# A change to a kernel

A Trainium2 kernel in Tile. Each change is traced through the code before it is run; then its result is given, and at the end why.

## The inputs

From the reference program:

~~~python
D_MODEL = 1024
BATCH = 1
SEQ = 512
DEPTH = 2
GRID_W = 64
CTX_LEN = 256
ROPE_THETA = 10000.0
NORM_EPS = 1e-6
NEG_INF = -1e30
BLOCK = 128
WINDOW = 128
A_HEADS = 8
A_KV_HEADS = 2
A_HEAD_DIM = 64
B_HEADS = 4
B_QK_DIM = 64
B_V_DIM = 2 * B_QK_DIM
A_Q_W = A_HEADS * A_HEAD_DIM
A_KV_W = A_KV_HEADS * A_HEAD_DIM
B_QK_W = B_HEADS * 2 * B_QK_DIM
B_V_W = B_HEADS * B_V_DIM
AB_Q_W = A_Q_W + B_QK_W
AB_IN_W = AB_Q_W + 2 * A_KV_W + B_QK_W + B_V_W
AB_OUT_W = A_Q_W + B_V_W
C_HEADS = 16
C_Q_LORA = 384
C_KV_LORA = 256
C_NOPE = 64
C_ROPE = 32
C_V = 64
C_IN_W = C_Q_LORA + C_KV_LORA + C_ROPE
C_OUT_W = C_HEADS * C_V
FFN_HIDDEN = ((8 * D_MODEL + 3 * 256 - 1) // (3 * 256)) * 256
N_EVEN = (DEPTH + 1) // 2
N_ODD = DEPTH // 2
F32 = jnp.float32
kernel_name = 'hybrid_dit_swa_diff_mla_prefix'
_drawn_inputs = setup_inputs
def setup_inputs(seed: int = 0) -> dict:
    key = jax.random.key(seed)
    ks = jax.random.split(key, 20)
    def nrm(k, shape, scale):
        return jax.random.normal(k, shape, F32) * scale
    d = D_MODEL
    return {
        'x': nrm(ks[0], (BATCH, SEQ, d), 1.0),
        'c': nrm(ks[1], (BATCH, d), 1.0),
        'ctx': nrm(ks[2], (BATCH, CTX_LEN, d), 1.0),
        'c_ctx': nrm(ks[3], (d,), 1.0),
        'ada_w': nrm(ks[4], (DEPTH, d, 6 * d), 0.5 * d ** -0.5),
        'ada_b': nrm(ks[5], (DEPTH, 6 * d), 0.01),
        'norm_g': 1.0 + nrm(ks[6], (DEPTH, 4, d), 0.05),
        'ffn_w13': nrm(ks[7], (DEPTH, d, 2 * FFN_HIDDEN), d ** -0.5),
        'ffn_w2': nrm(ks[8], (DEPTH, FFN_HIDDEN, d), FFN_HIDDEN ** -0.5),
        'ab_w_in': nrm(ks[9], (N_EVEN, d, AB_IN_W), d ** -0.5),
        'ab_w_out': nrm(ks[10], (N_EVEN, AB_OUT_W, d), AB_OUT_W ** -0.5),
        'ab_sink': nrm(ks[11], (N_EVEN, A_HEADS), 0.5),
        'diff_lambda': nrm(ks[12], (N_EVEN, 4, B_QK_DIM), 0.1),
        'diff_subln_g': 1.0 + nrm(ks[13], (N_EVEN, B_V_DIM), 0.05),
        'mla_w_in': nrm(ks[14], (N_ODD, d, C_IN_W), d ** -0.5),
        'mla_q_norm_g': 1.0 + nrm(ks[15], (N_ODD, C_Q_LORA), 0.05),
        'mla_kv_norm_g': 1.0 + nrm(ks[16], (N_ODD, C_KV_LORA), 0.05),
        'mla_wq_b': nrm(ks[17], (N_ODD, C_Q_LORA, C_HEADS * (C_NOPE + C_ROPE)), C_Q_LORA ** -0.5),
        'mla_wkv_b': nrm(ks[18], (N_ODD, C_KV_LORA, C_HEADS * (C_NOPE + C_V)), C_KV_LORA ** -0.5),
        'mla_w_out': nrm(ks[19], (N_ODD, C_OUT_W, d), C_OUT_W ** -0.5),
    }
def setup_inputs(seed=0):
    import zlib
    import numpy as np
    out = dict(_drawn_inputs(seed))
    spreads = {}
    factors = {'ab_sink': 55.296,
     'diff_lambda': 3.827,
     'diff_subln_g': 3.257,
     'mla_q_norm_g': 8.0,
     'mla_kv_norm_g': 3.924}
    for name, (base, spread) in spreads.items():
        noise = np.random.default_rng([zlib.crc32(name.encode()), seed]).standard_normal(out[name].shape)
        drawn = base * np.exp(spread * noise) if base else spread * noise
        out[name] = jnp.asarray(drawn.astype(out[name].dtype))
    for name, factor in factors.items():
        out[name] = (out[name] * factor).astype(out[name].dtype)
    return out
~~~

## The kernel

This version passes the check below.

~~~python
from contextlib import ExitStack
import numpy as np
import concourse.bass as bass
import concourse.tile as tile
from concourse import mybir
F32 = mybir.dt.float32
F32R = mybir.dt.float32r
BF16 = mybir.dt.bfloat16
AF = mybir.ActivationFunctionType
ALU = mybir.AluOpType
AX = mybir.AxisListType
PSUM = bass.MemoryType.PSUM
DRAM = bass.MemoryType.DRAM
P = 128
D = 1024
NK = D // P
NX = 512
NC = 256
NT = NX + NC
HID = 2816
NF = HID // P
CHUNKS = (4, 4, 4, 4, 2, 4)
EPS = 1e-6
LAM0 = 0.2
MLA_SCALE = 96 ** -0.5
def pack_cols(inp):
    parts, at, off = [], {}, 0
    def put(name, a):
        nonlocal off
        a = np.ascontiguousarray(a).reshape(P, -1)
        at[name] = (off, a.shape[1])
        off += a.shape[1]
        parts.append(a)
    def fp(v):
        return v.reshape(-1, P).T
    cc = np.stack([inp["c"][0], inp["c_ctx"]], axis=-1)
    put("cc", cc.reshape(NK, P, 2).transpose(1, 0, 2))
    put("ada_b", inp["ada_b"].reshape(2, 48, P).transpose(2, 0, 1))
    put("norm_g", inp["norm_g"].reshape(2, 4, NK, P).transpose(3, 0, 1, 2))
    put("subg", inp["diff_subln_g"][0].reshape(P, 1))
    put("qg", fp(inp["mla_q_norm_g"][0]))
    put("kvg", fp(inp["mla_kv_norm_g"][0]))
    return np.concatenate(parts, axis=1), at
def pack_weights(inp):
    parts, at, off = [], {}, 0
    def put(name, w):
        nonlocal off
        n, m = w.shape
        a = w.reshape(n // P, P, m).transpose(1, 0, 2).reshape(P, -1)
        at[name] = (off, a.shape[1])
        off += a.size
        parts.append(a.reshape(-1))
    w = inp["ab_w_in"][0]
    put("k0", w[:, 1024:1152])
    for i in range(4):
        put(f"k{i + 1}", w[:, 1280 + 128 * i:1408 + 128 * i])
    v = np.concatenate([w[:, 1152:1280], w[:, 1792:2304]], axis=1)
    for i in range(4):
        put(f"va{i}", v[256 * i:256 * i + 256, 0:384])
    for i in range(2):
        put(f"vb{i}", v[512 * i:512 * i + 512, 384:640])
    for i in range(8):
        put(f"q{i}", w[:, 128 * i:128 * i + 128])
    for l in range(2):
        w13 = inp["ffn_w13"][l]
        for f in range(NF):
            put(f"g{l}_{f}", w13[:, 128 * f:128 * f + 128])
            put(f"u{l}_{f}", w13[:, HID + 128 * f:HID + 128 * f + 128])
    w = inp["mla_w_in"][0]
    for i, (a, b) in enumerate(((0, 3), (3, 6), (6, 8))):
        put(f"mkv{i}", w[128 * a:128 * b, 384:672])
    for i in range(4):
        put(f"mq{i}", w[256 * i:256 * i + 256, 0:384])
    wq = inp["mla_wq_b"][0].reshape(384, 16, 96)
    wkv = inp["mla_wkv_b"][0].reshape(256, 16, 128)
    for i in range(8):
        put(f"qn{i}", wq[:, 2 * i:2 * i + 2, 0:64].reshape(384, 128))
        put(f"kn{i}", wkv[:, 2 * i:2 * i + 2, 0:64].reshape(256, 128))
    for i in range(4):
        put(f"qr{i}", wq[:, 4 * i:4 * i + 4, 64:96].reshape(384, 128))
        put(f"kv{i}", wkv[:, 4 * i:4 * i + 4, 64:128].reshape(256, 256))
    return np.concatenate(parts), at
def rope_tables():
    out = []
    t = np.arange(NX)
    for rot, scale in ((64, 1.0), (64, 0.125), (32, 1.0), (32, MLA_SCALE)):
        ax = rot // 2
        inv = (np.float32(10000.0) ** (-np.arange(0, ax, 2, dtype=np.float32) / np.float32(ax))).astype(np.float32)
        d = np.arange(P) % rot
        j = d % ax
        pos = np.where((d // ax)[:, None] == 0, (t // 64)[None], (t % 64)[None]).astype(np.float32)
        ang = (pos * inv[j % (ax // 2)][:, None]).astype(np.float32).astype(np.float64)
        sgn = np.where(j < ax // 2, -1.0, 1.0)[:, None]
        out += [np.cos(ang) * scale, np.sin(ang) * sgn * scale]
    return np.stack(out, axis=1).astype(np.float32)
def build(tc, d, cat, wat):
    nc = tc.nc
    top = ExitStack()
    def pool(stack, name, bufs=1, side="left", **kw):
        return stack.enter_context(tc.tile_pool(name=name, bufs=bufs, side=side, reuse_waits="tile", **kw))
    def psum(stack, name):
        return stack.enter_context(tc.tile_pool(name=name, bufs=1, space=PSUM, reuse_waits="tile"))
    def sub(out, a, hi):
        nc.vector.tensor_sub(out, a, hi.bitcast(F32))
    def scale_by(out, a, s):
        nc.gpsimd.tensor_scalar(out, a, s, 1.0, op0=ALU.mult, op1=ALU.mult)
    def move(out, in_):
        nc.sync.dma_start(out.bitcast(F32), in_.bitcast(F32))
    cst = pool(top, "cst")
    tiny = pool(top, "tiny", bufs=12)
    wst = pool(top, "wst", bufs=4)
    dram = top.enter_context(tc.tile_pool(name="dram", bufs=1, space=DRAM))
    def ctile(shape, name, dt=F32):
        return cst.tile(shape, dt, tag=name, name=name)
    def small(n=1):
        return tiny.tile([P, 4], F32, tag="tiny", name="tiny")[:, 0:n]
    ncol = d["cols"].shape[1]
    cols = ctile([P, ncol], "cols")
    nc.sync.dma_start(cols, d["cols"])
    def col(name):
        a, n = cat[name]
        return cols[:, a:a + n]
    ident = ctile([P, P], "ident")
    nc.gpsimd.memset(ident, 0.0)
    nc.gpsimd.affine_select(out=ident, in_=ident, compare_op=ALU.not_equal, fill=1.0, base=0,
                            pattern=[[-1, P]], channel_multiplier=1)
    identb = ctile([P, P], "identb", BF16)
    nc.vector.tensor_copy(identb, ident)
    mleft = ctile([P, P], "mleft", BF16)
    nc.gpsimd.memset(mleft, 0.0)
    nc.gpsimd.affine_select(out=mleft, in_=mleft, compare_op=ALU.is_ge, fill=-1e30, base=0,
                            pattern=[[1, P]], channel_multiplier=-1)
    mright = ctile([P, P], "mright", BF16)
    nc.gpsimd.memset(mright, 0.0)
    nc.gpsimd.affine_select(out=mright, in_=mright, compare_op=ALU.is_ge, fill=-1e30, base=0,
                            pattern=[[-1, P]], channel_multiplier=1)
    junk = ctile([P, D], "junk", BF16)
    nhalf = ctile([P, 1], "nhalf")
    nc.gpsimd.memset(nhalf, -0.5)
    ones = ctile([P, 1], "ones")
    nc.gpsimd.memset(ones, 1.0)
    sink = ctile([P, 8], "sink")
    nc.sync.dma_start(sink, d["ab_sink"].to_broadcast([P, 8]))
    g08 = ctile([P, 1], "g08")
    nc.vector.tensor_scalar(g08, col("subg"), 1.0 - LAM0, None, op0=ALU.mult)
    scst = ctile([P, NK, 32], "scst")
    nc.gpsimd.memset(scst, 0.0)
    nc.scalar.activation(scst[:, :, 0:2], col("cc").rearrange("p (k s) -> p k s", s=2), AF.Silu)
    mods = [ctile([P, 48, 2], f"mod{l}") for l in range(2)]
    amod = [[ctile([P, NK, 2], f"amod{l}{i}") for i in range(2)] for l in range(2)]
    ggc = [[ctile([P, NK, 2], f"ggc{l}{i}") for i in range(2)] for l in range(2)]
    ng = col("norm_g").rearrange("p (l i k) -> p l i k", l=2, i=4)
    adab = col("ada_b").rearrange("p (l n) -> p l n", l=2)
    def load(src, width):
        st = wst.tile([P, 1024], F32, tag="wst", name="wst")
        nc.sync.dma_start(st[:, 0:width], src)
        return st[:, 0:width]
    def split(wp, st):
        width = st.shape[1]
        h = wp.tile([P, width], F32R, tag="wh", name="wh")
        l = wp.tile([P, width], F32R, tag="wl", name="wl")
        nc.scalar.copy(h, st)
        sub(l, st, h)
        return h, l
    def unit(wp, name):
        off, width = wat[name]
        return split(wp, load(d["wpk"][off:off + P * width].rearrange("(p w) -> p w", p=P), width))
    def mm3(terms, outs, n):
        for k in range(n):
            sh, sl = terms(k)
            for i, (s, m) in enumerate(((sh, 0), (sh, 1), (sl, 0))):
                for ps, mov in outs:
                    nc.tensor.matmul(ps, s, mov(k)[m], start=(k == 0 and i == 0), stop=(k == n - 1 and i == 2))
    def ada_round(l, r, ps, tmp, tag="nt"):
        acc = ps.tile([P, 512], F32, tag=tag, name="ada")
        for k in range(NK):
            st = [load(d["ada_w"][l, k * P:(k + 1) * P, 2048 * r + 1024 * h:2048 * r + 1024 * h + 1024], 1024)
                  for h in range(2)]
            for q in range(4):
                nc.tensor.matmul(acc[32 * q:32 * q + 32, :], scst[:, k, :], st[q // 2][:, 512 * (q % 2):512 * (q % 2) + 512],
                                 start=(k == 0), stop=(k == NK - 1), tile_position=(0, 32 * q))
            yield
        sb = tmp.tile([P, 512], F32, tag="adasb", name="adasb", bufs=1)
        nc.vector.tensor_copy(sb, acc)
        tp = ps.tile([P, 512], F32, tag=tag, name="adat")
        for b in range(4):
            nc.tensor.transpose(tp[:, P * b:P * b + P], sb[:, P * b:P * b + P], ident)
        src = tp.rearrange("p (b q r) -> p q b r", b=4, q=4)[:, :, :, 0:2]
        dst = mods[l][:, 16 * r:16 * r + 16, :].rearrange("p (q b) s -> p q b s", q=4)
        bias = adab[:, l, 16 * r:16 * r + 16].rearrange("p (q b) -> p q b", q=4)
        nc.vector.tensor_add(dst, src, bias.unsqueeze(3).to_broadcast([P, 4, 4, 2]))
        def mk(out, chunk, gi, one):
            g = ng[:, l, gi, :].unsqueeze(2).to_broadcast([P, NK, 2])
            nc.vector.scalar_tensor_tensor(out, mods[l][:, 8 * chunk:8 * chunk + 8, :], one, g,
                                           op0=ALU.add, op1=ALU.mult)
        if r == 0:
            mk(amod[l][0], 1, 0, 1.0)
        elif r == 1:
            mk(ggc[l][0], 2, 1, 0.0)
        else:
            mk(amod[l][1], 4, 2, 1.0)
            mk(ggc[l][1], 5, 3, 0.0)
        yield
    def ada_rounds(l, rs, ps, tmp):
        for r in rs:
            yield from ada_round(l, r, ps, tmp)
    def steps(gen, n):
        for _ in range(n):
            if next(gen, gen) is gen:
                break
    def gate_rows(l, i, s, ps, dst):
        for j in range(2):
            tp = ps.tile([P, 512], F32, tag="nt", name="ggt")
            for b in range(4):
                nc.tensor.transpose(tp[:, P * b:P * b + P], ggc[l][i][:, 4 * j + b, s:s + 1].to_broadcast([P, P]), ident)
            nc.scalar.copy(dst[:, 512 * j:512 * j + 512], tp)
    def rstd(ss):
        r = small()
        nc.gpsimd.tensor_scalar(r, ss, EPS, None, op0=ALU.add)
        nc.gpsimd.tensor_tensor(r, r, nhalf, op=ALU.pow)
        return r
    def mean_sq(src, width, junk):
        ss = small()
        nc.scalar.activation(junk, src, AF.Square, scale=float(width) ** -0.5, accum_out=ss)
        return ss
    def transpose_mod(xn, l, i, s, hT, c0, tmp, ps):
        for j in range(2):
            tp = ps.tile([P, 512], F32, tag="nt", name="ntp")
            for b in range(4):
                nc.tensor.transpose(tp[:, P * b:P * b + P], xn[:, P * (4 * j + b):P * (4 * j + b) + P], ident)
            h = tmp.tile([P, 4, P], F32, tag="hf", name="hf")
            a = amod[l][i][:, 4 * j:4 * j + 4, s].unsqueeze(2).to_broadcast([P, 4, P])
            b = mods[l][:, 24 * i + 4 * j:24 * i + 4 * j + 4, s].unsqueeze(2).to_broadcast([P, 4, P])
            nc.vector.tensor_mul(h, tp.rearrange("p (k t) -> p k t", k=4), a)
            nc.gpsimd.tensor_add(h, h, b)
            oh = hT[0][:, 4 * j:4 * j + 4, c0:c0 + P]
            nc.scalar.copy(oh, h)
            sub(hT[1][:, 4 * j:4 * j + 4, c0:c0 + P], h, oh)
    def norm_mod(xt, xn, l, i, s, hT, c0, tmp, ps):
        nc.scalar.mul(xn, xt, rstd(mean_sq(xt, D, junk)))
        transpose_mod(xn, l, i, s, hT, c0, tmp, ps)
    def residual(y, xt, gg, t):
        r = rstd(mean_sq(y, D, junk))
        nc.vector.scalar_tensor_tensor(t, y, r, gg, op0=ALU.mult, op1=ALU.mult)
        nc.gpsimd.tensor_add(xt, xt, t)
    xd = [[dram.tile([P, D], F32, tag=f"xd{i}_{t}", name=f"xd{i}_{t}") for t in range(6)] for i in range(3)]
    def x_in(t):
        return d["x"][P * t:P * t + P, :] if t < 4 else d["ctx"][P * (t - 4):P * (t - 4) + P, :]
    def swap_mask(q):
        return [i ^ q for i in range(32)]
    def rope(ps, dst, cos, sin, q, tmp, rows=P):
        sh = tmp.tile([P, NX], F32, tag="ropesh", name="ropesh")[0:rows]
        nc.vector.stream_shuffle(sh, ps, swap_mask(q))
        nc.vector.tensor_mul(dst, ps, cos)
        nc.gpsimd.tensor_mul(sh, sh, sin)
        nc.vector.tensor_add(dst, dst, sh)
    def halves(hT):
        def x(k):
            return hT[0][:, k, 0:NX], hT[1][:, k, 0:NX]
        def c(k):
            return hT[0][:, k, NX:NT], hT[1][:, k, NX:NT]
        return x, c
    def ktiles(hl, w=P):
        return lambda k: (hl[0][:, w * k:w * k + w], hl[1][:, w * k:w * k + w])
    def make_hT(pl, n=NT):
        return [pl.tile([P, NK, n], F32R, tag=f"hT{i}", name=f"hT{i}") for i in range(2)]
    s_l0 = ExitStack()
    qo = pool(s_l0, "qo")
    QO = qo.tile([P, 8, NT], F32, tag="QO", name="QO")
    s_kv = ExitStack()
    s_p1 = ExitStack()
    hp = pool(s_p1, "hT_a", side="right")
    hT = make_hT(hp)
    s_n = ExitStack()
    tn = pool(s_n, "tn", bufs=3, side="right")
    psn = psum(s_n, "psn")
    smn = lambda: None
    with s_n:
        class PS:
            def __init__(self, pl, bufs):
                self.pl, self.bufs = pl, bufs
            def tile(self, shape, dt, tag, name):
                return self.pl.tile(shape, dt, tag=tag, name=name, bufs=self.bufs[tag])
        psn_ = PS(psn, {"nt": 4, "ada": 2})
        xT = tn.tile([P, NK, NT], F32, tag="xT", name="xT", bufs=1)
        xts = []
        for t in range(6):
            xt = tn.tile([P, D], F32, tag="xt", name="xt", bufs=6)
            nc.sync.dma_start(xt, x_in(t))
            xts.append(xt)
        for _ in ada_round(0, 0, psn_, tn, "ada"):
            pass
        for t, xt in enumerate(xts):
            nc.scalar.mul(xt, xt, rstd(mean_sq(xt, D, junk)))
            for j in range(2):
                tp = psn_.tile([P, 512], F32, tag="nt", name="ntp")
                for b in range(4):
                    nc.tensor.transpose(tp[:, P * b:P * b + P], xt[:, P * (4 * j + b):P * (4 * j + b) + P], ident)
                nc.vector.tensor_copy(xT[:, 4 * j:4 * j + 4, P * t:P * t + P], tp.rearrange("p (k t) -> p k t", k=4))
        for k in range(NK):
            for s, c0, c1 in ((0, 0, NX), (1, NX, NT)):
                nc.gpsimd.tensor_scalar(xT[:, k, c0:c1], xT[:, k, c0:c1], amod[0][0][:, k, s:s + 1], mods[0][:, k, s:s + 1],
                                        op0=ALU.mult, op1=ALU.add)
            nc.scalar.copy(hT[0][:, k, :], xT[:, k, :])
            sub(hT[1][:, k, :], xT[:, k, :], hT[0][:, k, :])
    wp = pool(s_p1, "w_a", bufs=4, side="right")
    tp1 = pool(s_p1, "t_a", bufs=2, side="right")
    ps1 = PS(psum(s_p1, "ps_a"), {"big": 2, "sm": 2, "nt": 2})
    kvp = pool(s_kv, "kv")
    KS = kvp.tile([P, 10, NT], F32R, tag="KS", name="KS")
    VA = kvp.tile([P, 6, 2, 2, 64], F32R, tag="VA", name="VA")
    VB = kvp.tile([P, 2, 6, 512], F32R, tag="VB", name="VB")
    tabs = tp1.tile([P, 4, NX], F32, tag="tabs", name="tabs", bufs=1)
    nc.sync.dma_start(tabs, d["tabs"][:, 0:4, :])
    ada = ada_rounds(0, (1, 2), ps1, tp1)
    def feat(name, wpl, src, ps, n=NK):
        steps(ada, 1)
        w = unit(wpl, name)
        big = ps.tile([P, 1024], F32, tag="big", name="fps")
        x, c = halves(src)
        mm3(ktiles(w), [(big[:, 0:NX], x), (big[:, NX:NT], c)], n)
        return big
    for i in range(5):
        big = feat(f"k{i}", wp, hT, ps1)
        r = tp1.tile([P, NT], F32, tag="kr", name="kr")
        rope(big[:, 0:NX], r[:, 0:NX], tabs[:, 0, :], tabs[:, 1, :], 16, tp1)
        nc.scalar.copy(r[:, NX:NT], big[:, NX:NT])
        ka, kb = KS[:, 2 * i, :], KS[:, 2 * i + 1, :]
        nc.scalar.copy(ka[0:64], r[0:64])
        nc.scalar.copy(kb[64:128], r[64:128])
        sub(ka[64:128], r[0:64], ka[0:64])
        sub(kb[0:64], r[64:128], kb[64:128])
    def tok(t, src, slabs, width, n=NK):
        per = [s[0].shape[1] // width for s in slabs]
        idx = [(u, j) for u, c in enumerate(per) for j in range(c)]
        def mov(k):
            u, j = idx[k]
            return tuple(slabs[u][m][:, width * j:width * j + width] for m in range(2))
        return lambda ps: mm3(lambda k: (src[0][:, k, P * t:P * t + P], src[1][:, k, P * t:P * t + P]), [(ps, mov)], n)
    va = [unit(wp, f"va{i}") for i in range(4)]
    for t in range(6):
        steps(ada, 1)
        ps = ps1.tile([P, 512], F32, tag="sm", name="vps")
        tok(t, hT, va, 384)(ps[:, 0:384])
        pa = ps[:, 0:128].rearrange("p (g d) -> p g d", g=2)
        nc.scalar.copy(VA[:, t, :, 0, :], pa)
        sub(VA[:, t, :, 1, :], pa, VA[:, t, :, 0, :])
        nc.scalar.copy(VB[:, 0, t, 0:256], ps[:, 128:384])
        sub(VB[:, 1, t, 0:256], ps[:, 128:384], VB[:, 0, t, 0:256])
    vb = [unit(wp, f"vb{i}") for i in range(2)]
    for t in range(6):
        ps = ps1.tile([P, 512], F32, tag="sm", name="vps")
        tok(t, hT, vb, 256)(ps[:, 0:256])
        nc.scalar.copy(VB[:, 0, t, 256:512], ps[:, 0:256])
        sub(VB[:, 1, t, 256:512], ps[:, 0:256], VB[:, 0, t, 256:512])
    for i in range(8):
        big = feat(f"q{i}", wp, hT, ps1)
        rope(big[:, 0:NX], QO[:, i, 0:NX], tabs[:, 2, :], tabs[:, 3, :], 16, tp1)
        nc.scalar.mul(QO[:, i, NX:NT], big[:, NX:NT], 0.125)
    steps(ada, 99)
    s_p1.close()
    s_p2 = ExitStack()
    qsp = pool(s_p2, "qs", bufs=2, side="right")
    pp = pool(s_p2, "pp", bufs=8, side="right")
    pt = pool(s_p2, "pt", bufs=4, side="right")
    ta = pool(s_p2, "ta", bufs=2, side="right")
    ps2 = PS(psum(s_p2, "ps_b"), {"sc": 2, "pv": 2, "tp": 2})
    nlam = ctile([P, 1], "nlam")
    lamv = ta.tile([P, 4, 64], F32, tag="lamv", name="lamv", bufs=1)
    nc.sync.dma_start(lamv.rearrange("p a b -> p (a b)"), d["diff_lambda"].to_broadcast([P, 256]))
    lp = ta.tile([P, 2, 64], F32, tag="lp", name="lp", bufs=1)
    nc.vector.tensor_mul(lp, lamv[:, 0:4:2, :], lamv[:, 1:4:2, :])
    le = small(2)
    nc.vector.reduce_sum(le, lp, axis=AX.X)
    nc.scalar.activation(le, le, AF.Exp)
    nc.vector.tensor_sub(nlam, le[:, 1:2], le[:, 0:1])
    nc.vector.tensor_scalar(nlam, nlam, -LAM0, None, op0=ALU.add)
    def stacks(f):
        res = []
        r = QO[:, f, :]
        xa = qsp.tile([P, NT], F32R, tag="xa", name="xa")
        ya = qsp.tile([P, NT], F32R, tag="ya", name="ya")
        nc.scalar.copy(xa, r)
        nc.gpsimd.tensor_sub(ya, r, xa.bitcast(F32))
        for nm, a in (("xb", xa), ("yb", ya)):
            b = qsp.tile([P, NT], F32R, tag=nm, name=nm)
            move(b[0:64], a[64:128])
            move(b[64:128], a[64:128])
            move(a[64:128], a[0:64])
            res.append((a, b))
        return [(res[0][0], res[1][0]), (res[0][1], res[1][1])]
    def qk(out, q, ks, t, k0, k1, extra=()):
        nc.tensor.matmul(out, q[0][:, P * t:P * t + P], ks[:, k0:k1], start=True, stop=False)
        nc.tensor.matmul(out, q[1][:, P * t:P * t + P], ks[:, k0:k1], start=False, stop=not extra)
        for n, (o, m) in enumerate(extra):
            nc.tensor.matmul(o, identb, m, start=False, stop=(n == len(extra) - 1))
    def exp_max(ps, p, total):
        mx = small()
        nc.vector.reduce_max(mx, ps, axis=AX.X, negate=True)
        nc.scalar.activation(p, ps, AF.Exp, bias=mx, accum_out=total)
    def softmax(ps, p):
        sm = small()
        exp_max(ps, p, sm)
        nc.vector.reciprocal(sm, sm)
        return sm
    def transposed(blocks, ps, ptp):
        n = len(blocks)
        tp = ps.tile([P, 512], F32, tag="tp", name="tp")
        for b, a in enumerate(blocks):
            nc.tensor.transpose(tp[:, P * b:P * b + P], a, ident)
        h = ptp.tile([P, 512], F32R, tag="pth", name="pth")[:, 0:P * n]
        l = ptp.tile([P, 512], F32R, tag="ptl", name="ptl")[:, 0:P * n]
        nc.scalar.copy(h, tp[:, 0:P * n])
        sub(l, tp[:, 0:P * n], h)
        return h, l
    def fold(pv, n, dst, tmp):
        t = tmp.tile([64, NX], F32, tag="fold", name="fold")
        nc.scalar.copy(t[:, 0:n], pv[64:128, 0:n])
        nc.vector.tensor_add(dst, pv[0:64, 0:n], t[:, 0:n])
    def head_a(h, q):
        g = h // 4
        ks = KS[:, g, :]
        pts = []
        for i in range(4):
            j0, j1 = max(0, i - 1), min(3, i + 1)
            L = P * (j1 - j0 + 1)
            a0 = 512 - L
            ps = ps2.tile([P, 1024], F32, tag="sc", name="sca")
            nc.vector.tensor_copy(ps[:, a0 - 1:a0], sink[:, h:h + 1])
            extra = []
            if i > 0:
                extra.append((ps[:, a0:a0 + P], mleft))
            if i < 3:
                extra.append((ps[:, 512 - P:512], mright))
            qk(ps[:, a0:512], q, ks, i, P * j0, P * j1 + P, extra)
            qk(ps[:, 512:768], q, ks, i, NX, NT)
            p = pp.tile([P, 768], F32, tag="p", name="p")
            r = softmax(ps[:, a0 - 1:768], p[:, 0:L + 257])
            scale_by(p[:, 1:L + 257], p[:, 1:L + 257], r)
            pts.append((p, j0, L))
        ps = ps2.tile([P, 1024], F32, tag="sc", name="sca")
        pc = pp.tile([P, 768], F32, tag="p", name="pc")
        for c in range(2):
            nc.vector.tensor_copy(ps[:, 512 * c + 255:512 * c + 256], sink[:, h:h + 1])
            qk(ps[:, 512 * c + 256:512 * c + 512], q, ks, 4 + c, NX, NT)
            o = pc[:, 257 * c:257 * c + 257]
            r = softmax(ps[:, 512 * c + 255:512 * c + 512], o)
            scale_by(o, o, r)
        pv = ps2.tile([P, 512], F32, tag="pv", name="pva")
        for c in range(2):
            hl = transposed([p[:, 1 + L + P * c:1 + L + P * c + P] for p, _, L in pts], ps2, pt)
            for n in range(2):
                nc.tensor.matmul(pv[:, 0:NX], VA[:, 4 + c, g].rearrange("p a b -> p (a b)"), hl[n],
                                 start=(c == 0 and n == 0), stop=False)
        for j in range(4):
            qs = [i for i in (j - 1, j, j + 1) if 0 <= i < 4]
            hl = transposed([pts[i][0][:, 1 + P * (j - pts[i][1]):1 + P * (j - pts[i][1]) + P] for i in qs], ps2, pt)
            for n in range(2):
                nc.tensor.matmul(pv[:, P * qs[0]:P * qs[-1] + P], VA[:, j, g].rearrange("p a b -> p (a b)"), hl[n],
                                 start=False, stop=(j == 3 and n == 1))
        r0 = 64 * (h % 2)
        fold(pv, NX, QO[r0:r0 + 64, h // 2, 0:NX], ta)
        pv = ps2.tile([P, 512], F32, tag="pv", name="pva")
        hl = transposed([pc[:, 257 * t + 1 + P * c:257 * t + 1 + P * c + P] for c in range(2) for t in range(2)], ps2, pt)
        for c in range(2):
            for n in range(2):
                nc.tensor.matmul(pv[:, 0:NC], VA[:, 4 + c, g].rearrange("p a b -> p (a b)"),
                                 hl[n][:, 256 * c:256 * c + 256], start=(c == 0 and n == 0), stop=(c == 1 and n == 1))
        fold(pv, NC, QO[r0:r0 + 64, h // 2, NX:NT], ta)
    def head_b(h, qs):
        s1 = tiny.tile([P, 8], F32, tag="s1", name="s1", bufs=2)
        def combine(p1, p2, t, s2):
            c = small()
            nc.vector.reciprocal(s2, s2)
            nc.gpsimd.tensor_scalar(c, s2, s1[:, t:t + 1], nlam, op0=ALU.mult, op1=ALU.mult)
            if t % 2 == 0:
                nc.vector.scalar_tensor_tensor(p1, p2, c, p1, op0=ALU.mult, op1=ALU.add)
            else:
                scale_by(p2, p2, c)
                nc.gpsimd.tensor_add(p1, p1, p2)
        o = QO[:, 4 + h, :]
        sq = ta.tile([P, NT], F32, tag="sq", name="sq")
        for pr in range(3):
            k0 = NX if pr == 2 else 0
            pts = []
            for t in (2 * pr, 2 * pr + 1):
                pm = []
                s2 = small()
                for m in range(2):
                    ks = KS[:, 2 + 2 * h + m, :]
                    ps = ps2.tile([P, 1024], F32, tag="sc", name="scb")
                    if pr < 2:
                        qk(ps[:, 0:NX], qs[m], ks, t, 0, NX)
                    qk(ps[:, NX:NT], qs[m], ks, t, NX, NT)
                    p = pp.tile([P, 768], F32, tag=("p", "p2")[m], name="p", bufs=(8, 3)[m])
                    exp_max(ps[:, k0:NT], p[:, k0:NT], (s1[:, t:t + 1], s2)[m])
                    pm.append(p[:, k0:NT])
                combine(pm[0], pm[1], t, s2)
                pts.append(pm[0])
            pv = ps2.tile([P, 512], F32, tag="pv", name="pvb")
            nj = (NT - k0) // P
            for j in range(0, nj, 2):
                hh, ll = transposed([p[:, P * i:P * i + P] for i in (j, j + 1) for p in pts], ps2, pt)
                for i in range(2):
                    for n, (a, b) in enumerate(((0, hh), (0, ll), (1, hh))):
                        nc.tensor.matmul(pv[:, 0:256], VB[:, a, k0 // P + j + i, P * h:P * h + P], b[:, 256 * i:256 * i + 256],
                                         start=(j + i == 0 and n == 0), stop=(j + i == nj - 1 and n == 2))
            c0 = 256 * pr
            nc.scalar.copy(o[:, c0:c0 + 256], pv[:, 0:256])
            nc.scalar.activation(sq[:, c0:c0 + 256], pv[:, 0:256], AF.Square)
        ms = ps2.tile([P, 512], F32, tag="tp", name="ms")
        for t in range(6):
            nc.tensor.matmul(ms[:, t:t + 1], sq[:, P * t:P * t + P], ones, start=True, stop=True)
        r = tiny.tile([P, 8], F32, tag="tiny8", name="tiny8")[:, 0:6]
        nc.vector.scalar_tensor_tensor(r, s1[:, 0:6], EPS * P, s1[:, 0:6], op0=ALU.mult, op1=ALU.mult)
        nc.vector.tensor_add(r, r, ms[:, 0:6])
        nc.vector.tensor_scalar(r, r, 1.0 / P, None, op0=ALU.mult)
        nc.gpsimd.tensor_tensor(r, r, nhalf.to_broadcast([P, 6]), op=ALU.pow)
        for t0, t1 in ((0, 4), (4, 6)):
            rb = ps2.tile([P, 512], F32, tag="pv", name="rb")
            for t in range(t0, t1):
                nc.tensor.transpose(rb[:, P * (t - t0):P * (t - t0) + P], r[:, t:t + 1].to_broadcast([P, P]), ident)
            oo = o[:, P * t0:P * t1]
            nc.vector.scalar_tensor_tensor(oo, oo, g08, rb[:, 0:P * (t1 - t0)], op0=ALU.mult, op1=ALU.mult)
    for f in range(4):
        q = stacks(f)
        head_a(2 * f, q[0])
        head_a(2 * f + 1, q[1])
    for h in range(4):
        head_b(h, stacks(4 + h))
    s_p2.close()
    s_kv.close()
    def out_proj(l, src, names, xsrc, xdst, hT, nt, stack):
        wo = pool(stack, f"w_o{l}", bufs=8)
        to = pool(stack, f"t_o{l}", bufs=2)
        pso = PS(psum(stack, f"ps_o{l}"), {"big": 2, "sm": 2, "nt": 2})
        gg = to.tile([P, 2, D], F32, tag="gg", name="gg", bufs=1)
        for s in range(1 + (nt > 4)):
            gate_rows(l, 0, s, pso, gg[:, s, :])
        w = [split(wo, load(names[P * k:P * k + P, :], D)) for k in range(NK)]
        for t in range(nt):
            xt = to.tile([P, D], F32, tag="xt", name="xt", bufs=3)
            nc.sync.dma_start(xt, xsrc(t))
            oh = to.tile([P, NK, P], F32R, tag="oh", name="oh")
            ol = to.tile([P, NK, P], F32R, tag="ol", name="ol")
            nc.scalar.copy(oh, src[:, :, P * t:P * t + P])
            sub(ol, src[:, :, P * t:P * t + P], oh)
            y = pso.tile([P, 1024], F32, tag="big", name="y")
            mm3(lambda k: (oh[:, k, :], ol[:, k, :]),
                [(y[:, 512 * n:512 * n + 512], lambda k, n=n: tuple(w[k][m][:, 512 * n:512 * n + 512] for m in range(2)))
                 for n in range(2)], NK)
            xn = to.tile([P, D], F32, tag="xn", name="xn", bufs=2)
            residual(y, xt, gg[:, int(t >= 4), :], xn)
            nc.sync.dma_start(xdst(t), xt)
            norm_mod(xt, xn, l, 1, int(t >= 4), hT, P * t, to, pso)
    def ffn(l, hT, nt, xsrc, finish, stack, side=None):
        ntok = P * nt
        wp = pool(stack, f"w_f{l}", bufs=6)
        ap = pool(stack, f"a_f{l}", bufs=5)
        tf = pool(stack, f"t_f{l}", bufs=2)
        yp = pool(stack, f"y_f{l}")
        psf = PS(psum(stack, f"ps_f{l}"), {"big": 2, "sm": 2, "nt": 2})
        yacc = yp.tile([P, nt, D], F32, tag="yacc", name="yacc")
        gg = yp.tile([P, 2, D], F32, tag="gg", name="gg")
        for s in range(1 + (nt > 4)):
            gate_rows(l, 1, s, psf, gg[:, s, :])
        x, c = halves(hT)
        filler = side(psf, tf) if side else None
        f0 = 0
        for ci, cn in enumerate(CHUNKS):
            acts = []
            for f in range(f0, f0 + cn):
                pss = []
                if side:
                    steps(filler, 1 + (f % 4 == 0))
                for nm in "gu":
                    w = unit(wp, f"{nm}{l}_{f}")
                    big = psf.tile([P, 1024], F32, tag="big", name="fg")
                    outs = [(big[:, 0:NX], x)] + ([(big[:, NX:NT], c)] if nt > 4 else [])
                    mm3(ktiles(w), outs, NK)
                    pss.append(big[:, 0:ntok])
                a = tf.tile([P, ntok], F32, tag="act", name="act")
                nc.scalar.activation(a, pss[0], AF.Silu)
                nc.vector.tensor_mul(a, pss[1], a)
                ah = ap.tile([P, ntok], F32R, tag="ah", name="ah")
                al = ap.tile([P, ntok], F32R, tag="al", name="al")
                nc.scalar.copy(ah, a)
                sub(al, a, ah)
                acts.append((ah, al))
            w2 = [split(wp, load(d["ffn_w2"][l, P * f:P * f + P, :], D)) for f in range(f0, f0 + cn)]
            for t in range(nt):
                for n in range(2):
                    ps = psf.tile([P, 512], F32, tag="sm", name="yps")
                    mm3(lambda k: tuple(acts[k][m][:, P * t:P * t + P] for m in range(2)),
                        [(ps, lambda k: tuple(w2[k][m][:, 512 * n:512 * n + 512] for m in range(2)))], cn)
                    ya = yacc[:, t, 512 * n:512 * n + 512]
                    if ci == 0:
                        nc.vector.tensor_copy(ya, ps)
                    else:
                        nc.vector.tensor_add(ya, ps, ya)
                if ci == len(CHUNKS) - 1:
                    xt = tf.tile([P, D], F32, tag="xt", name="xt", bufs=3)
                    nc.sync.dma_start(xt, xsrc(t))
                    residual(yacc[:, t, :], xt, gg[:, int(t >= 4), :], yacc[:, t, :])
                    finish(t, xt, yacc[:, t, :], tf, psf)
            f0 += cn
    s_o = ExitStack()
    s_h2 = ExitStack()
    hT2 = make_hT(pool(s_h2, "hT_b", side="right"))
    out_proj(0, QO, d["ab_w_out"], x_in, lambda t: xd[0][t], hT2, 6, s_o)
    s_o.close()
    s_l0.close()
    s_f = ExitStack()
    hT3 = [None]
    def finish0(t, xt, xn, tmp, ps):
        if t < 4:
            nc.sync.dma_start(xd[1][t], xt)
        norm_mod(xt, xn, 1, 0, int(t >= 4), hT2, P * t, tmp, ps)
    ffn(0, hT2, 6, lambda t: xd[0][t], finish0, s_f,
        lambda ps, tmp: ada_rounds(1, range(3), ps, tmp))
    s_f.close()
    s_l1 = ExitStack()
    o1 = pool(s_l1, "o1")
    OT = o1.tile([P, 8, NX], F32, tag="OT", name="OT")
    s_m = ExitStack()
    lat = pool(s_m, "lat")
    kvT = [lat.tile([P, 2, NT], F32R, tag=f"kvT{i}", name=f"kvT{i}") for i in range(2)]
    qT = [lat.tile([P, 3, NX], F32R, tag=f"qT{i}", name=f"qT{i}") for i in range(2)]
    KR = [lat.tile([32, NT], F32R, tag=f"KR{i}", name=f"KR{i}") for i in range(2)]
    tabm = lat.tile([P, 4, NX], F32, tag="tabm", name="tabm")
    nc.sync.dma_start(tabm, d["tabs"][:, 4:8, :])
    s_mi = ExitStack()
    wp = pool(s_mi, "w_m", bufs=5)
    tm = pool(s_mi, "t_m", bufs=3)
    psm = PS(psum(s_mi, "ps_m"), {"sm": 4, "nt": 4})
    krT = tm.tile([32, NT], F32, tag="krT", name="krT", bufs=1)
    def lat_T(t, ps, g, dst, n, extra):
        w = P * n + extra
        xn = tm.tile([P, 512], F32, tag="ln", name="ln")
        r = rstd(mean_sq(ps[:, 0:P * n], P * n, xn[:, 0:P * n]))
        nc.vector.tensor_scalar(xn[:, 0:P * n], ps[:, 0:P * n], r, None, op0=ALU.mult)
        if extra:
            nc.scalar.copy(xn[:, P * n:w], ps[:, P * n:w])
        tp = psm.tile([P, 512], F32, tag="nt", name="ltp")
        for b in range(n):
            nc.tensor.transpose(tp[:, P * b:P * b + P], xn[:, P * b:P * b + P], ident)
        if extra:
            nc.tensor.transpose(tp[0:extra, P * n:P * n + P], xn[:, P * n:w], ident)
            nc.scalar.copy(krT[:, P * t:P * t + P], tp[0:extra, P * n:P * n + P])
        h = tm.tile([P, 3, P], F32, tag="lh", name="lh")
        nc.vector.tensor_mul(h[:, 0:n, :], tp[:, 0:P * n].rearrange("p (k t) -> p k t", k=n),
                             g.unsqueeze(2).to_broadcast([P, n, P]))
        oh = dst[0][:, :, P * t:P * t + P]
        nc.scalar.copy(oh, h[:, 0:n, :])
        sub(dst[1][:, :, P * t:P * t + P], h[:, 0:n, :], oh)
    wkv = [unit(wp, f"mkv{i}") for i in range(3)]
    for t in range(6):
        ps = psm.tile([P, 512], F32, tag="sm", name="kvps")
        tok(t, hT2, wkv, 288)(ps[:, 0:288])
        lat_T(t, ps, col("kvg"), kvT, 2, 32)
    wq = [unit(wp, f"mq{i}") for i in range(4)]
    for t in range(4):
        ps = psm.tile([P, 512], F32, tag="sm", name="qps")
        tok(t, hT2, wq, 384)(ps[:, 0:384])
        lat_T(t, ps, col("qg"), qT, 3, 0)
    krr = tm.tile([32, NT], F32, tag="krr", name="krr", bufs=1)
    rope(krT[:, 0:NX], krr[:, 0:NX], tabm[0:32, 0, :], tabm[0:32, 1, :], 8, tm, rows=32)
    nc.vector.tensor_copy(krr[:, NX:NT], krT[:, NX:NT])
    nc.scalar.copy(KR[0], krr)
    sub(KR[1], krr, KR[0])
    s_mi.close()
    s_h2.close()
    s_ma = ExitStack()
    wp = pool(s_ma, "w_n", bufs=4, side="right")
    kqp = pool(s_ma, "kq", bufs=2, side="right")
    vp = pool(s_ma, "v1", bufs=2, side="right")
    pp1 = pool(s_ma, "pp1", bufs=6, side="right")
    pt1 = pool(s_ma, "pt1", bufs=3, side="right")
    tq = pool(s_ma, "tq", bufs=2, side="right")
    psb = PS(psum(s_ma, "ps_n"), {"sc": 2, "pv": 2, "tp": 2})
    kv_x = lambda k: tuple(kvT[m][:, k, 0:NX] for m in range(2))
    kv_c = lambda k: tuple(kvT[m][:, k, NX:NT] for m in range(2))
    q_x = lambda k: tuple(qT[m][:, k, :] for m in range(2))
    def mla_proj(p):
        g = p // 2
        if p % 2 == 0:
            w = unit(wp, f"kv{g}")
            V = vp.tile([P, 6, 4, 2, 64], F32R, tag="V", name="V")
            for t in range(6):
                ps = psb.tile([P, 512], F32, tag="tp", name="vps")
                mm3(lambda k: tuple(kvT[m][:, k, P * t:P * t + P] for m in range(2)),
                    [(ps[:, 0:256], ktiles(w, 256))], 2)
                v = ps[:, 0:256].rearrange("p (h d) -> p h d", h=4)
                nc.scalar.copy(V[:, t, :, 0, :], v)
                sub(V[:, t, :, 1, :], v, V[:, t, :, 0, :])
            w = unit(wp, f"qr{g}")
            ps = psb.tile([P, 512], F32, tag="tp", name="qrps")
            mm3(ktiles(w), [(ps, q_x)], 3)
            rq = tq.tile([P, NX], F32, tag="rq", name="rq")
            rope(ps, rq, tabm[:, 2, :], tabm[:, 3, :], 8, tq)
            RQ = [kqp.tile([P, NX], F32R, tag=f"RQ{m}", name="RQ") for m in range(2)]
            nc.scalar.copy(RQ[0], rq)
            sub(RQ[1], rq, RQ[0])
            state["V"], state["RQ"] = V, RQ
        w = unit(wp, f"kn{p}")
        big = psb.tile([P, 1024], F32, tag="sc", name="knps")
        mm3(ktiles(w), [(big[:, 0:NX], kv_x), (big[:, NX:NT], kv_c)], 2)
        K = [kqp.tile([P, 2, NT], F32R, tag=f"K{m}", name="K") for m in range(2)]
        nc.scalar.copy(K[0][:, 0, :], big[:, 0:NT])
        sub(K[1][:, 0, :], big[:, 0:NT], K[0][:, 0, :])
        w = unit(wp, f"qn{p}")
        ps = psb.tile([P, 512], F32, tag="tp", name="qnps")
        mm3(ktiles(w), [(ps, q_x)], 3)
        Q = [kqp.tile([P, 2, NX], F32R, tag=f"Q{m}", name="Q") for m in range(2)]
        nc.scalar.mul(Q[0][:, 0, :], ps, MLA_SCALE)
        nc.vector.scalar_tensor_tensor(Q[1][:, 0, :], ps, MLA_SCALE, Q[0][:, 0, :].bitcast(F32),
                                       op0=ALU.mult, op1=ALU.subtract)
        for m in range(2):
            for a, rope_rows in ((K[m], lambda e: KR[m]),
                                 (Q[m], lambda e: state["RQ"][m][64 * (p % 2) + 32 * e:64 * (p % 2) + 32 * e + 32])):
                move(a[0:64, 1, :], a[64:128, 0, :])
                for e in range(2):
                    move(a[64:96, e, :], rope_rows(e))
        return K, Q, state["V"]
    def mla_head(h, K, Q, V):
        e = h % 2
        r0 = 64 * e
        for pr in range(2):
            pts = []
            for i in (2 * pr, 2 * pr + 1):
                ps = psb.tile([P, 1024], F32, tag="sc", name="scm")
                for n, (a, b) in enumerate(((0, 0), (0, 1), (1, 0))):
                    for k0, k1 in ((0, NX), (NX, NT)):
                        nc.tensor.matmul(ps[:, k0:k1], Q[a][0:96, e, P * i:P * i + P], K[b][0:96, e, k0:k1],
                                         start=(n == 0), stop=(n == 2))
                p = pp1.tile([P, 768], F32, tag="p", name="p")
                r = softmax(ps[:, 0:NT], p)
                scale_by(p, p, r)
                pts.append(p)
            pv = psb.tile([P, 512], F32, tag="pv", name="pvm")
            for j in range(0, 6, 2):
                hl = transposed([p[:, P * c:P * c + P] for c in (j, j + 1) for p in pts], psb, pt1)
                for c in range(2):
                    for n in range(2):
                        nc.tensor.matmul(pv[:, 0:256], V[:, j + c, h % 4].rearrange("p a b -> p (a b)"),
                                         hl[n][:, 256 * c:256 * c + 256],
                                         start=(j + c == 0 and n == 0), stop=(j + c == 5 and n == 1))
            fold(pv, 256, OT[r0:r0 + 64, h // 2, 256 * pr:256 * pr + 256], tq)
    state = {}
    nxt = mla_proj(0)
    for p in range(8):
        cur = nxt
        if p < 7:
            nxt = mla_proj(p + 1)
        for e in range(2):
            mla_head(2 * p + e, *cur)
    s_ma.close()
    s_m.close()
    s_o = ExitStack()
    s_h4 = ExitStack()
    hT4 = make_hT(pool(s_h4, "hT_d", side="right"), NX)
    out_proj(1, OT, d["mla_w_out"], lambda t: xd[1][t], lambda t: xd[2][t], hT4, 4, s_o)
    s_o.close()
    s_l1.close()
    s_f = ExitStack()
    def finish1(t, xt, xn, tmp, ps):
        nc.sync.dma_start(d["out"][P * t:P * t + P, :], xt)
    ffn(1, hT4, 4, lambda t: xd[2][t], finish1, s_f)
    s_f.close()
    s_h4.close()
    top.close()
def kernel(**inputs):
    import concourse.bacc as bacc
    from concourse.bass_utils import run_bass_kernel_spmd
    inp = {k: np.asarray(v) for k, v in inputs.items()}
    cols, cat = pack_cols(inp)
    wpk, wat = pack_weights(inp)
    arrays = {
        "x": inp["x"][0], "ctx": inp["ctx"][0], "cols": cols, "wpk": wpk, "tabs": rope_tables(),
        "ada_w": inp["ada_w"], "ab_w_out": inp["ab_w_out"][0], "mla_w_out": inp["mla_w_out"][0],
        "ffn_w2": inp["ffn_w2"], "ab_sink": inp["ab_sink"], "diff_lambda": inp["diff_lambda"].reshape(1, 256),
    }
    arrays = {k: np.ascontiguousarray(v) for k, v in arrays.items()}
    nc = bacc.Bacc("TRN2", target_bir_lowering=False, num_devices=1)
    d = {k: nc.dram_tensor(f"in_{k}", v.shape, F32, kind="ExternalInput").ap() for k, v in arrays.items()}
    d["out"] = nc.dram_tensor("out", (NX, D), F32, kind="ExternalOutput").ap()
    with tile.TileContext(nc, schedule_with_timeline_sim=True) as tc:
        build(tc, d, cat, wat)
    r = run_bass_kernel_spmd(nc, [{f"in_{k}": v for k, v in arrays.items()}], core_ids=[0])
    return r.results[0]["out"].reshape(1, NX, D)
~~~

## The check

Each version is built for the chip and then run in the instruction-level simulator with its race detector on. The run must end, and the outputs must be finite and agree with the reference within bounds. A version can fail by a data race, a semaphore race, a deadlock, NaN or inf, wrong values, a read of memory that it has not written, or a refusal by the build. The simulator fills memory that was never written with NaN and refuses most reads of bytes that still belong to an earlier tile. Tile gives a tile its slot at its first write; tiles of one tag take their slots in the order in which the code first writes them, while other ready work may be reordered; a deadlock over slots is found when the kernel is built.

## Change 1, to the kernel above

~~~diff
--- before.py
+++ after.py
@@ -108,7 +108,7 @@
         nc.sync.dma_start(out.bitcast(F32), in_.bitcast(F32))
     cst = pool(top, "cst")
     tiny = pool(top, "tiny", bufs=12)
-    wst = pool(top, "wst", bufs=4)
+    wst = pool(top, "wst", bufs=3)
     dram = top.enter_context(tc.tile_pool(name="dram", bufs=1, space=DRAM))
     def ctile(shape, name, dt=F32):
         return cst.tile(shape, dt, tag=name, name=name)
@@ -151,8 +151,8 @@
     ggc = [[ctile([P, NK, 2], f"ggc{l}{i}") for i in range(2)] for l in range(2)]
     ng = col("norm_g").rearrange("p (l i k) -> p l i k", l=2, i=4)
     adab = col("ada_b").rearrange("p (l n) -> p l n", l=2)
-    def load(src, width):
-        st = wst.tile([P, 1024], F32, tag="wst", name="wst")
+    def load(src, width, pl=None, nb=None):
+        st = (pl or wst).tile([P, 1024], F32, tag="wst", name="wst", bufs=nb or 3)
         nc.sync.dma_start(st[:, 0:width], src)
         return st[:, 0:width]
     def split(wp, st):
@@ -171,10 +171,10 @@
             for i, (s, m) in enumerate(((sh, 0), (sh, 1), (sl, 0))):
                 for ps, mov in outs:
                     nc.tensor.matmul(ps, s, mov(k)[m], start=(k == 0 and i == 0), stop=(k == n - 1 and i == 2))
-    def ada_round(l, r, ps, tmp, tag="nt"):
+    def ada_round(l, r, ps, tmp, tag="nt", ttag=None, nb=2):
         acc = ps.tile([P, 512], F32, tag=tag, name="ada")
         for k in range(NK):
-            st = [load(d["ada_w"][l, k * P:(k + 1) * P, 2048 * r + 1024 * h:2048 * r + 1024 * h + 1024], 1024)
+            st = [load(d["ada_w"][l, k * P:(k + 1) * P, 2048 * r + 1024 * h:2048 * r + 1024 * h + 1024], 1024, tmp, nb)
                   for h in range(2)]
             for q in range(4):
                 nc.tensor.matmul(acc[32 * q:32 * q + 32, :], scst[:, k, :], st[q // 2][:, 512 * (q % 2):512 * (q % 2) + 512],
@@ -182,7 +182,7 @@
             yield
         sb = tmp.tile([P, 512], F32, tag="adasb", name="adasb", bufs=1)
         nc.vector.tensor_copy(sb, acc)
-        tp = ps.tile([P, 512], F32, tag=tag, name="adat")
+        tp = ps.tile([P, 512], F32, tag=ttag or tag, name="adat")
         for b in range(4):
             nc.tensor.transpose(tp[:, P * b:P * b + P], sb[:, P * b:P * b + P], ident)
         src = tp.rearrange("p (b q r) -> p q b r", b=4, q=4)[:, :, :, 0:2]
@@ -201,9 +201,9 @@
             mk(amod[l][1], 4, 2, 1.0)
             mk(ggc[l][1], 5, 3, 0.0)
         yield
-    def ada_rounds(l, rs, ps, tmp):
+    def ada_rounds(l, rs, ps, tmp, *tags):
         for r in rs:
-            yield from ada_round(l, r, ps, tmp)
+            yield from ada_round(l, r, ps, tmp, *tags)
     def steps(gen, n):
         for _ in range(n):
             if next(gen, gen) is gen:
@@ -288,7 +288,7 @@
             xt = tn.tile([P, D], F32, tag="xt", name="xt", bufs=6)
             nc.sync.dma_start(xt, x_in(t))
             xts.append(xt)
-        for _ in ada_round(0, 0, psn_, tn, "ada"):
+        for _ in ada_round(0, 0, psn_, tn, "ada", nb=8):
             pass
         for t, xt in enumerate(xts):
             nc.scalar.mul(xt, xt, rstd(mean_sq(xt, D, junk)))
@@ -310,8 +310,11 @@
     KS = kvp.tile([P, 10, NT], F32R, tag="KS", name="KS")
     VA = kvp.tile([P, 6, 2, 2, 64], F32R, tag="VA", name="VA")
     VB = kvp.tile([P, 2, 6, 512], F32R, tag="VB", name="VB")
-    tabs = tp1.tile([P, 4, NX], F32, tag="tabs", name="tabs", bufs=1)
-    nc.sync.dma_start(tabs, d["tabs"][:, 0:4, :])
+    def rope_tabs(i):
+        tabs = tp1.tile([P, 2, NX], F32, tag="tabs", name="tabs", bufs=1)
+        nc.sync.dma_start(tabs, d["tabs"][:, i:i + 2, :])
+        return tabs
+    tabs = rope_tabs(0)
     ada = ada_rounds(0, (1, 2), ps1, tp1)
     def feat(name, wpl, src, ps, n=NK):
         steps(ada, 1)
@@ -353,9 +356,10 @@
         tok(t, hT, vb, 256)(ps[:, 0:256])
         nc.scalar.copy(VB[:, 0, t, 256:512], ps[:, 0:256])
         sub(VB[:, 1, t, 256:512], ps[:, 0:256], VB[:, 0, t, 256:512])
+    tabs = rope_tabs(2)
     for i in range(8):
         big = feat(f"q{i}", wp, hT, ps1)
-        rope(big[:, 0:NX], QO[:, i, 0:NX], tabs[:, 2, :], tabs[:, 3, :], 16, tp1)
+        rope(big[:, 0:NX], QO[:, i, 0:NX], tabs[:, 0, :], tabs[:, 1, :], 16, tp1)
         nc.scalar.mul(QO[:, i, NX:NT], big[:, NX:NT], 0.125)
     steps(ada, 99)
     s_p1.close()
@@ -364,7 +368,7 @@
     pp = pool(s_p2, "pp", bufs=8, side="right")
     pt = pool(s_p2, "pt", bufs=4, side="right")
     ta = pool(s_p2, "ta", bufs=2, side="right")
-    ps2 = PS(psum(s_p2, "ps_b"), {"sc": 2, "pv": 2, "tp": 2})
+    ps2 = PS(psum(s_p2, "ps_b"), {"sc": 2, "pv": 1, "tp": 2, "ada": 1})
     nlam = ctile([P, 1], "nlam")
     lamv = ta.tile([P, 4, 64], F32, tag="lamv", name="lamv", bufs=1)
     nc.sync.dma_start(lamv.rearrange("p a b -> p (a b)"), d["diff_lambda"].to_broadcast([P, 256]))
@@ -522,12 +526,16 @@
                 nc.tensor.transpose(rb[:, P * (t - t0):P * (t - t0) + P], r[:, t:t + 1].to_broadcast([P, P]), ident)
             oo = o[:, P * t0:P * t1]
             nc.vector.scalar_tensor_tensor(oo, oo, g08, rb[:, 0:P * (t1 - t0)], op0=ALU.mult, op1=ALU.mult)
+    ada = ada_rounds(1, range(3), ps2, ta, "ada", "tp")
     for f in range(4):
         q = stacks(f)
         head_a(2 * f, q[0])
+        steps(ada, 2)
         head_a(2 * f + 1, q[1])
+        steps(ada, 2)
     for h in range(4):
         head_b(h, stacks(4 + h))
+        steps(ada, 3)
     s_p2.close()
     s_kv.close()
     def out_proj(l, src, names, xsrc, xdst, hT, nt, stack):
@@ -553,7 +561,7 @@
             residual(y, xt, gg[:, int(t >= 4), :], xn)
             nc.sync.dma_start(xdst(t), xt)
             norm_mod(xt, xn, l, 1, int(t >= 4), hT, P * t, to, pso)
-    def ffn(l, hT, nt, xsrc, finish, stack, side=None):
+    def ffn(l, hT, nt, xsrc, finish, stack):
         ntok = P * nt
         wp = pool(stack, f"w_f{l}", bufs=6)
         ap = pool(stack, f"a_f{l}", bufs=5)
@@ -565,14 +573,11 @@
         for s in range(1 + (nt > 4)):
             gate_rows(l, 1, s, psf, gg[:, s, :])
         x, c = halves(hT)
-        filler = side(psf, tf) if side else None
         f0 = 0
         for ci, cn in enumerate(CHUNKS):
             acts = []
             for f in range(f0, f0 + cn):
                 pss = []
-                if side:
-                    steps(filler, 1 + (f % 4 == 0))
                 for nm in "gu":
                     w = unit(wp, f"{nm}{l}_{f}")
                     big = psf.tile([P, 1024], F32, tag="big", name="fg")
@@ -616,8 +621,7 @@
         if t < 4:
             nc.sync.dma_start(xd[1][t], xt)
         norm_mod(xt, xn, 1, 0, int(t >= 4), hT2, P * t, tmp, ps)
-    ffn(0, hT2, 6, lambda t: xd[0][t], finish0, s_f,
-        lambda ps, tmp: ada_rounds(1, range(3), ps, tmp))
+    ffn(0, hT2, 6, lambda t: xd[0][t], finish0, s_f)
     s_f.close()
     s_l1 = ExitStack()
     o1 = pool(s_l1, "o1")
@@ -627,8 +631,8 @@
     kvT = [lat.tile([P, 2, NT], F32R, tag=f"kvT{i}", name=f"kvT{i}") for i in range(2)]
     qT = [lat.tile([P, 3, NX], F32R, tag=f"qT{i}", name=f"qT{i}") for i in range(2)]
     KR = [lat.tile([32, NT], F32R, tag=f"KR{i}", name=f"KR{i}") for i in range(2)]
-    tabm = lat.tile([P, 4, NX], F32, tag="tabm", name="tabm")
-    nc.sync.dma_start(tabm, d["tabs"][:, 4:8, :])
+    tabm = lat.tile([P, 2, NX], F32, tag="tabm", name="tabm")
+    nc.sync.dma_start(tabm, d["tabs"][:, 6:8, :])
     s_mi = ExitStack()
     wp = pool(s_mi, "w_m", bufs=5)
     tm = pool(s_mi, "t_m", bufs=3)
@@ -664,7 +668,9 @@
         tok(t, hT2, wq, 384)(ps[:, 0:384])
         lat_T(t, ps, col("qg"), qT, 3, 0)
     krr = tm.tile([32, NT], F32, tag="krr", name="krr", bufs=1)
-    rope(krT[:, 0:NX], krr[:, 0:NX], tabm[0:32, 0, :], tabm[0:32, 1, :], 8, tm, rows=32)
+    tabk = tm.tile([32, 2, NX], F32, tag="tabk", name="tabk", bufs=1)
+    nc.sync.dma_start(tabk, d["tabs"][0:32, 4:6, :])
+    rope(krT[:, 0:NX], krr[:, 0:NX], tabk[:, 0, :], tabk[:, 1, :], 8, tm, rows=32)
     nc.vector.tensor_copy(krr[:, NX:NT], krT[:, NX:NT])
     nc.scalar.copy(KR[0], krr)
     sub(KR[1], krr, KR[0])
@@ -697,7 +703,7 @@
             ps = psb.tile([P, 512], F32, tag="tp", name="qrps")
             mm3(ktiles(w), [(ps, q_x)], 3)
             rq = tq.tile([P, NX], F32, tag="rq", name="rq")
-            rope(ps, rq, tabm[:, 2, :], tabm[:, 3, :], 8, tq)
+            rope(ps, rq, tabm[:, 0, :], tabm[:, 1, :], 8, tq)
             RQ = [kqp.tile([P, NX], F32R, tag=f"RQ{m}", name="RQ") for m in range(2)]
             nc.scalar.copy(RQ[0], rq)
             sub(RQ[1], rq, RQ[0])
~~~

### Trace

1. The diff in order.
 - `wst` pool: bufs 4 to 3. `load` takes a pool and a count, tag "wst".
 - `ada_round`: weight tiles go to `tmp` with `nb` slots; the transpose tile takes tag `ttag or tag`. `ada_rounds` forwards tags.
 - First round: nb=8 in `tn`.
 - `tabs`: [P,2,NX], bufs=1, filled twice (rows 0:2, then 2:4); the q loop reads indices 0 and 1.
 - `ps2`: sc 2, pv 1, tp 2, ada 1.
 - Layer 1 ada moves from `ffn(0)` to the attention loops; `side` and `filler` go.
 - `tabm` holds rows 6:8; new `tabk` [32,2,NX] in `tm` holds rows 4:6; two rope calls change index.

2. Can `wst` with 3 slots starve? Its callers are now `unit`, and `split(wo, load(...))` and `split(wp, load(...))`. Each load is followed at once by `nc.scalar.copy(h, st)` and `sub(l, st, h)`, the only readers. No caller holds two unsplit tiles. Load 4 waits for the split of load 1, which is earlier in the code. `bufs=nb or 3` gives 3, matching the pool.

3. Can the ada weight tiles starve at nb=2? One trip makes h=0 and h=1, then four matmuls read `st[0]`, `st[0]`, `st[1]`, `st[1]`. At k=0 both slots fill. At k=1 the two loads wait for the k=0 matmuls, which need only `scst`, `acc` and those tiles. At k=7 the same holds. Two tiles are live at most, so the cycle does not form. Tag "wst" in `tp1` and `ta` has no other user.

4. Arguments: `ada_rounds(1, range(3), ps2, ta, "ada", "tp")` gives tag="ada", ttag="tp", nb=2. `ada_rounds(0, (1, 2), ps1, tp1)` gives tag="nt", ttag=None, nb=2. The first round gives tag="ada" with nb=8, and `psn_` has "ada": 2. Every tag exists in its `PS` dictionary.

5. PSUM in phase 2: sc is [P,1024] fp32, 4096 bytes or 2 banks, times 2 is 4 banks. pv 1, tp 2, ada 1. The sum is 8 banks of 2 KiB, and the Trainium skill's PSUM page gives 8 per partition. It fits exactly.

6. Does pv with one slot deadlock? In `head_a` the first pv takes the slot at the c=0 matmul, collects the c and j matmuls, and ends with `fold(pv, NX, ...)`. The second pv is first written after that fold in code. Its readers are the second fold. In `head_b`, for pr=0,1,2, pv is read by `nc.scalar.copy` and the Square before the next pv; `rb` for (0,4) is read by its multiply before `rb` for (4,6). No pv reader stands after the next pv's first write, so each wait points backward.

7. Does the long-lived `acc` block anything? It has tag "ada" alone, one slot. Round 1's acc waits for round 0's `tensor_copy(sb, acc)`, which waits for 32 earlier matmuls. `adat` takes a "tp" slot between heads. All earlier `transposed` tiles are read by their copy and `sub` before the `steps` call, and `ms` is read inside `head_b`. `adat` itself is read by the `tensor_add` into `mods` in the same step. `adasb`, bufs=1, is released by the four transposes of its round.

8. Does its accumulation survive interleaving with attention matmuls? The start flag falls at k=0 for each q, into partitions 32q to 32q+31. The PSUM page says first_mm clears bits over one bank and the quadrants written. The four groups occupy four quadrants, and the bank belongs to `acc` alone while it lives. Matmuls of the heads go to other banks. All 128 partitions by 512 columns are written before `sb` reads them, since `scst[:, k, :]` has 32 columns.

9. Does layer 1 ada finish? Each round yields 8 times in the k loop and once at the end, 9 calls, so 27 for three rounds. Calls: f loop 4 × (2+2) = 16, h loop 4 × 3 = 12, total 28. Call 9 writes `amod[1][0]`, call 18 `ggc[1][0]`, call 27 `amod[1][1]` and `ggc[1][1]`. Call 28 meets the exhausted generator and breaks. The first readers are `finish0` through `norm_mod(... 1, 0 ...)`, then `gate_rows(1, 0, ...)`, later in the code. The loss of the filler in `ffn` therefore leaves nothing unwritten.

10. `ada` is rebound after `steps(ada, 99)`. `feat` reads that name, but its last call is `q7` in phase 1, before the rebind. Layer 0's 18 steps end before `s_p1.close()`.

11. Space in phase 1, in bytes. Before: wst 16384, t_a = adasb 2048 + tabs 8192 + ropesh 4096 + kr 6144 = 20480; together 36864. After: wst 12288, t_a = 2048 + 4096 + 4096 + 6144 + wst 8192 = 24576; together 36864. The rest is qo 24576, kv 30720+6144+24576 = 61440, hT 49152, w_a 32768, giving 204800 with the above. Constants: cols 182 × 4 = 728, ident 512, three bf16 squares 768, junk 2048, scst 1024, mods 768, amod and ggc 512, small ones 48: 6408. tiny 192+64+384 = 640. Total 211848 against about 208 KiB. Tight, but the phase total is unchanged by the diff.

12. Space in phase 2: wst 12288, qo 24576, kv 61440, qs 24576, pp 24576+9216, pt 16384, ta = 1024+512+4096+6144+8192+2048 = 22016. Sum 195072, plus 7048 is 202120, below about 208 KiB by over 10 KB. Initial phase: tn = 24576+24576+2048+32768 = 83968, plus 49152+24576+12288+7048 = 177032. It fits.

13. Tables. `rope_tables` stacks (64,1.0) at 0,1; (64,0.125) at 2,3; (32,1.0) at 4,5; (32,MLA_SCALE) at 6,7. The k loop takes 0,1 through `rope_tabs(0)`, the q loop 2,3 through `rope_tabs(2)`. Krope takes 4,5 through `tabk`, MLA q takes 6,7 through `tabm` indices 0,1. All four match the earlier rows.

14. Can the second `tabs` DMA overwrite rows still read by VectorE and GpSimd in the k ropes? It is a new tile on the one slot, so it waits for all readers of the first; those ropes precede it in code and depend on nothing after it. The q ropes read the new object, rebound before the loop.

15. `tabk` starts at partition 0 with 32 rows, as `krr` and `ropesh[0:32]` do; its DMA precedes the rope and its shape [32,512] matches `krT[:, 0:NX]`. All operands are fp32 in SBUF, legal for VectorE and GpSimd. `tabm` lost 4096 bytes and `tabk` added 4096.

16. Weighing: no fault was reached. The riskiest new access is the write of layer 1's `acc` and `adat` amid the heads with pv cut to one slot. It is closed by the 8-bank sum, by `nc.vector.tensor_copy(sb, acc)` before the next round, and by the 28 steps covering 27. Residual doubt lies in the tight phase 1 space, whose total did not change. The forecast is a pass.

Verdict before the run: it passes the check (chance of passing: 91 in 100).

### Result

The version passed the check.

## Why change 1 passed

A near version was refused by the build:

~~~text
ValueError: Not enough space for pool "t_o0" with 48 kb per partition, max_allocated=0 in MemoryType.SB. There was 44.65625 kb per partition left
  Pool allocated at kernel.py:100
  line 792, in kernel: build(tc, d, cat, wat)
  line 775, in build: top.close()
~~~

From that version to this one (the hunks that bear on the fault; 3 others are left out):

~~~diff
--- before.py
+++ after.py
@@ -152,6 +152,6 @@
     ng = col("norm_g").rearrange("p (l i k) -> p l i k", l=2, i=4)
     adab = col("ada_b").rearrange("p (l n) -> p l n", l=2)
-    def load(src, width, tag="wst"):
-        st = wst.tile([P, 1024], F32, tag=tag, name="wst", bufs={"wst": 3, "ast": 2}[tag])
+    def load(src, width, pl=None, nb=None):
+        st = (pl or wst).tile([P, 1024], F32, tag="wst", name="wst", bufs=nb or 3)
         nc.sync.dma_start(st[:, 0:width], src)
         return st[:, 0:width]
@@ -172,8 +172,8 @@
                 for ps, mov in outs:
                     nc.tensor.matmul(ps, s, mov(k)[m], start=(k == 0 and i == 0), stop=(k == n - 1 and i == 2))
-    def ada_round(l, r, ps, tmp, tag="nt", ttag=None):
+    def ada_round(l, r, ps, tmp, tag="nt", ttag=None, nb=2):
         acc = ps.tile([P, 512], F32, tag=tag, name="ada")
         for k in range(NK):
-            st = [load(d["ada_w"][l, k * P:(k + 1) * P, 2048 * r + 1024 * h:2048 * r + 1024 * h + 1024], 1024, "ast")
+            st = [load(d["ada_w"][l, k * P:(k + 1) * P, 2048 * r + 1024 * h:2048 * r + 1024 * h + 1024], 1024, tmp, nb)
                   for h in range(2)]
             for q in range(4):
@@ -289,5 +289,5 @@
             nc.sync.dma_start(xt, x_in(t))
             xts.append(xt)
-        for _ in ada_round(0, 0, psn_, tn, "ada"):
+        for _ in ada_round(0, 0, psn_, tn, "ada", nb=8):
             pass
         for t, xt in enumerate(xts):
~~~

The easiest place to break was SBUF space. In the near version `load` kept "wst" at 3 slots and "ast" at 2 in `wst`, a pool that lives to `top.close()`: 5 × 4096 = 20480 bytes in every phase.

At `out_proj(0, ...)` that stood beside `qo` 24576, `hT_b` 49152 and `w_o0` 65536. `t_o0` needs gg 8192 + xt 12288 + oh and ol 16384 + xn 8192 + hf 4096 = 49152, the message's 48 kb. Only 44.65625 kb (45728 bytes) was left, 3424 short.

Here `(pl or wst).tile(...)`, with the ada call passing `tmp, nb`, puts the weight slots in `tn`, `tp1` or `ta`. These close before `out_proj`. `wst` falls to 12288, so 53920 bytes remain and 4768 are spare.

The message's free space implies 205472 bytes besides `cst` and `tiny`. Phase 1 needs 204800, so 672 are spare. By the same count the MLA phase needs 196608 here; with the near version's larger `wst` and nothing else changed it would need 204800 (not run).

The rule comes from the message: the pools open together must fit in a partition. Slot order holds because each ada tile's matmuls precede the loads that reuse its slot.

On a chip. No chip run of this version is shown, and a pass in the simulator leaves that open.

The trace in hindsight. The forecast was right. Steps 2 to 9 close the slot, PSUM and coverage risks; step 11 closes the tightest space. Step 11 is false at "Total 211848": tiles are padded to 32 bytes, so `cst` is 6528, not 6408, and `tiny` 832, not 640. The padded total is 212160, and the message implies 672 spare bytes, not 1144. Step 12 carries the same 7048 where 7360 is right; its phases still fit. The space steps never sum `out_proj`, the phase where the near version failed, nor `ffn` or MLA. The result settles the doubt over phase 1 space and the single "pv" slot.

To carry over. When staging slots move between a pool open for the whole kernel and phase pools, add up every later phase with padded tile sizes, not only the phases that use the slots.
